# A change to a kernel

A Trainium2 kernel in raw Bass. Each change is traced through the code before it is run; then its result is given, and at the end why.

## The inputs

From the reference program:

~~~python
D_MODEL = 1024
BATCH = 1
SEQ = 256
DEPTH = 2
GRID_W = 64
CTX_LEN = 256
N_MIXERS = 2
N_ATTN_LAYERS = (DEPTH + 1) // 2
N_LRU_LAYERS = DEPTH // 2
HEAD_DIM = 64
N_HEADS = 16
N_KV_HEADS = 4
GROUP = N_HEADS // N_KV_HEADS
WINDOW = 128
ATTN_BLOCK = 128
ROPE_THETA = 10000.0
D_RNN = 1280
LRU_BLOCKS = 16
LRU_BLOCK_W = D_RNN // LRU_BLOCKS
CONV_W = 4
CONV_LEFT = 2
LRU_C = 8.0
N_EXPERTS = 64
TOP_K = 8
N_GROUPS = 8
TOPK_GROUPS = 4
D_EXPERT = 256
ROUTED_SCALE = 2.5
MOE_BLOCK = 128
RMS_EPS = 1e-6
kernel_name = 'hybrid_swa_sink_rglru_moe_dit'
~~~

The reference program's inputs, by name, type and shape:

~~~text
x: float32 [1, 256, 1024]
c: float32 [1, 1024]
ctx: float32 [1, 256, 1024]
c_ctx: float32 [1024]
ada_w: float32 [2, 1024, 6144]
ada_b: float32 [2, 6144]
norm1_g: float32 [2, 1024]
norm2_g: float32 [2, 1024]
attn_w_qkv: float32 [1, 1024, 1536]
attn_w_o: float32 [1, 1024, 1024]
attn_sink: float32 [1, 16]
lru_w_in: float32 [1, 1024, 2560]
lru_conv_w: float32 [1, 4, 1280]
lru_conv_b: float32 [1, 1280]
lru_wa: float32 [1, 2, 16, 80, 80]
lru_ba: float32 [1, 2, 1280]
lru_wx: float32 [1, 2, 16, 80, 80]
lru_bx: float32 [1, 2, 1280]
lru_lam: float32 [1, 2, 1280]
lru_w_out: float32 [1, 1280, 1024]
moe_router_w: float32 [2, 1024, 64]
moe_router_bias: float32 [2, 64]
moe_w_gate: float32 [2, 64, 1024, 256]
moe_w_up: float32 [2, 64, 1024, 256]
moe_w_down: float32 [2, 64, 256, 1024]
shared_w_gate: float32 [2, 1024, 256]
shared_w_up: float32 [2, 1024, 256]
shared_w_down: float32 [2, 256, 1024]
final_g: float32 [1024]
~~~

## The kernel

This version passes the check below. Parts that the changes do not touch are left out, as marked.

~~~python
import math
import concourse.bass as bass
from concourse import mybir
from contextlib import ExitStack
F32 = mybir.dt.float32
BF16 = mybir.dt.bfloat16
F32R = mybir.dt.float32r
I32 = mybir.dt.int32
U32 = mybir.dt.uint32
ALU = mybir.AluOpType
ACT = mybir.ActivationFunctionType
AX = mybir.AxisListType
P = 128
D = 1024
KD = D // P
SEQ = 256
CTX = 256
TOK = SEQ + CTX
LAT_TILES = SEQ // P
TILES = TOK // P
NMOD = 6
SH1, SC1, GATE1, SH2, SC2, GATE2 = range(NMOD)
# ... lines 23 to 26 left out
KV = 4
GROUP = HEADS // KV
HD = 64
QD = HEADS * HD
# ... lines 31 to 33 left out
SCALE = HD ** -0.5
NEG = -1e30
RNN = 1280
RB = 16
RW = RNN // RB
NB = RNN // P
HT = P // 2
def gate_tiles():
    tiles = []
    for j in range(RNN // HT):
        first, last = HT * j // RW * RW, (HT * j + HT - 1) // RW * RW + RW - 1
        tiles += [(j, k) for k in range(first // P, last // P + 1)]
    return tiles
GATE_TILES = gate_tiles()
# ... lines 48 to 73 left out
FIELD = {}
# ... lines 75 to 80 left out
    def __init__(self, eng, sem):
        self.eng, self.sem, self.n = eng, sem, 0
# ... lines 83 to 88 left out
class Core:
    def __init__(self, nc, stack, ins, table, out):
        self.nc, self.stack, self.ins, self.out = nc, stack, ins, out
        self.table_dram = table
        self.mod_rows = nc.dram_tensor("mod_rows", (2, 2, NMOD * D), F32, kind="Internal").ap()
        self.h2_rows = nc.dram_tensor("h2_rows", (TOK, D), F32, kind="Internal").ap()
        self.y_rows = nc.dram_tensor("y_rows", (TOK * TOPK, D), F32, kind="Internal").ap()
        self.mod_layer = 0
        self.sems = []
    def sem(self, name):
        self.sems.append(self.nc.alloc_semaphore(name=name))
        return self.sems[-1]
# ... lines 101 to 106 left out
    def mod_slots(self, first, n):
        return self.mods[:, first:first + n, :] if first < 8 else self.mods_rest[:, first - 8:first - 8 + n, :]
    def mod(self, t, m):
        return self.mod_slots(MOD_SLOT[self.mod_layer][t // LAT_TILES][m], 1)[:, 0, :]
    def mod_source(self, layer, stream, a, b):
        rows = self.mod_rows[layer, stream, a * D:b * D]
        return rows.partition_broadcast(P).rearrange("p (m d) -> p m d", d=D)
# ... lines 114 to 116 left out
class AdaGroups:
    W = 2 * D
    TILES = 4
    def __init__(self, g, tag, groups, bank, w, row, gains):
        self.g, self.groups, self.bank, self.bufs = g, groups, bank, len(w)
        self.count = len(groups) * KD
        self.w, self.row, self.gains = w, row, gains
        bufs = self.bufs
        self.w_in = [g.sem(f"{tag}_w_in{i}") for i in range(bufs)]
        self.small, self.used, self.added = g.sem(tag + "_small"), g.sem(tag + "_used"), g.sem(tag + "_added")
        self.ready, self.stored = g.sem(tag + "_ready"), g.sem(tag + "_stored")
    def scaled(self, n):
        part = self.groups[n][1]
# ... lines 130 to 132 left out
    def load_small(self, q):
        ins = self.g.ins
        for n, (layer, part) in enumerate(self.groups):
            for j in range(self.TILES):
                c0 = part * self.W + j * 512
# ... lines 138 to 143 left out
    def load(self, q, m):
        n, k = divmod(m, KD)
        layer, part = self.groups[n]
        if m >= self.bufs:
            q.wait_ge(self.used, m - self.bufs + 1)
        src = self.g.ins["ada_w"][layer].rearrange("(p k) n -> p k n", k=KD)[:, k, part * self.W:(part + 1) * self.W]
        q.dma_start(self.w[m % self.bufs], src).then_inc(self.w_in[m % self.bufs], 16)
    def project(self, pe, m):
        n, k = divmod(m, KD)
        if k == 0 and n:
            pe.wait_ge(self.added, n)
        pe.wait_ge(self.w_in[m % self.bufs], 16 * (m // self.bufs + 1))
        for j in range(self.TILES):
            last = pe.matmul(self.g.ps[32 * j:32 * j + 32, self.bank, :], self.g.cs[:, k, :], self.w[m % self.bufs][:, j * 512:(j + 1) * 512],
                             start=(k == 0), stop=(k == KD - 1))
        last.then_inc(self.used, 1)
    def finish(self, dve, n):
        dve.wait_ge(self.small, 16 * self.smalls())
        dve.wait_ge(self.used, KD * (n + 1))
        dve.tensor_tensor(self.row[:, n, :], self.g.ps[:, self.bank, :], self.row[:, n, :], ALU.add).then_inc(self.added, 1)
        dve.wait_ge(self.added, n + 1)
        if self.scaled(n):
            r = self.scaled(n)[0]
            dve.scalar_tensor_tensor(self.row[r, n, :], self.row[r, n, :], 1.0, self.gains[r, :], ALU.add, ALU.mult).then_inc(self.ready, 1)
        else:
            dve.sem_inc(self.ready, 1)
    def store(self, q, n):
        layer, part = self.groups[n]
        q.wait_ge(self.ready, n + 1)
        for s in range(2):
            for j in range(self.TILES):
                c0 = part * self.W + j * 512
                q.dma_start(self.g.mod_rows[layer, s:s + 1, c0:c0 + 512], self.row[32 * j + s:32 * j + s + 1, n, :]).then_inc(self.stored, 16)
    def wait_stored(self, q, n):
        q.wait_ge(self.stored, 16 * 2 * self.TILES * (n + 1))
def ada_phase(g):
    nc, ins = g.nc, g.ins
    with ExitStack() as st:
        sb = lambda n, s, d=F32: st.enter_context(nc.sbuf_tensor(n, s, d))
# ... lines 183 to 186 left out
        mod_in, x_in, consts = g.sem("mod_in0"), g.sem("x_in"), g.sem("consts")
        norm = NormRows(g, "n1", lambda t: g.mod(t, SH1), lambda t: g.mod(t, SC1))
        with nc.Block() as block:
            @block.sync
            def _(sp):
# ... lines 192 to 197 left out
                for stream in range(2):
                    sp.dma_start(g.mod_slots(2 * stream, 2), g.mod_source(0, stream, SH1, SC1 + 1)).then_inc(mod_in, 16)
# ... lines 200 to 206 left out
            def _(act):
# ... lines 208 to 213 left out
                for t in range(TILES):
                    norm.act(act, t)
            @block.tensor
            def _(pe):
                pe.wait_ge(c_silu, 2)
                for m in range(ada.count):
                    ada.project(pe, m)
            @block.vector
            def _(dve):
# ... lines 223 to 227 left out
                dve.tensor_copy(g.ident_bf[:], g.ident)
                dve.tensor_copy(g.mask_bf[:], g.field("mask"))
                dve.tensor_copy(g.before_bf[:], g.field("before"))
                ada.finish(dve, 0)
# ... lines 232 to 238 stand in the diff
        self.g, self.shift, self.gain = g, shift, gain
        self.squared, self.rooted = g.sem(tag + "_squared"), g.sem(tag + "_rooted")
        self.steps, self.ready = g.sem(tag + "_steps"), g.sem(tag + "_ready")
    def act(self, act, t):
        g = self.g
        act.activation(g.junk[:], g.x[:, t, :], ACT.Square, accum_out=g.sumsq[:, t:t + 1]).then_inc(self.squared, 1)
        act.wait_ge(self.squared, t + 1)
        act.activation(g.root[:, t:t + 1], g.sumsq[:, t:t + 1], ACT.Sqrt, bias=g.eps[:, 0:1], scale=1.0 / D).then_inc(self.rooted, 1)
    def dve(self, dve, t):
        g, h = self.g, self.g.h[:, t, :]
# ... lines 249 to 254 stand in the diff
            return
        rows.then_inc(self.steps, 1)
        dve.wait_ge(self.steps, 2 * t + 2)
        dve.tensor_tensor(h, h, self.shift(t), ALU.add).then_inc(self.ready, 1)
def qkv_phase(g, qT, kT, v):
    nc, ins = g.nc, g.ins
    PAIRS = HEADS // 2
    CH = 256
    NCH = QKV // CH
    HALF_Q = QD // 2
    with ExitStack() as st:
        sb = lambda n, s, d=F32: st.enter_context(nc.sbuf_tensor(n, s, d))
        h_hi = sb("n1_h_hi", [P, KD, TOK], F32R)
        h_lo = sb("n1_h_lo", [P, KD, TOK], F32R)
        w_hi = sb("qkv_w_hi", [P, 2, KD, CH], F32R)
        w_lo = sb("qkv_w_lo", [P, 2, KD, CH], F32R)
        w = qT[:].rearrange("p m c -> p (m c)").rearrange("p (q k c) -> p q k c", q=2, c=CH)
        qk = sb("qk", [P, TILES, QD + KVD])
        rot = g.h[:, 0, 0:CH]
        wide = lambda a: a.rearrange("p m d -> p (m d)")
        ada = AdaGroups(g, "ada1", [(0, 1), (0, 2)], 5, [wide(g.mods[:, 0:2, :]), wide(g.mods[:, 2:4, :]), wide(g.h[:, 2:4, :])],
                        g.h[:, 1, :].rearrange("p (n c) -> p n c", c=512), g.h[:, 0, 512:1024])
        g.mod_in = g.sem("mod_in1")
        w_ready = [g.sem(f"qkv_w_ready{q}") for q in range(2)]
# ... lines 279 to 281 left out
        hturned, h_high, h_split, hi_s, lo_s = (g.sem("qkv_" + n) for n in ("hturned", "h_high", "h_split", "hi_s", "lo_s"))
        projected, chain_s, kz = g.sem("qkv_projected"), g.sem("qkv_chain"), g.sem("k_zeroed")
        evac_a, evac_v = g.sem("qkv_evac_act"), g.sem("qkv_evac_dve")
        turned, turned_a, turned_v = g.sem("qk_turned"), g.sem("qk_turned_act"), g.sem("qk_turned_dve")
        jobs = [(c, t) for c in range(NCH) for t in range(TILES)]
        BANKS = 3
# ... lines 288 to 292 left out
        chunks = [("q", m) for m in range(PAIRS)] + [("k", m) for m in range(KV // 2)]
        def evacuated(eng, n):
            eng.wait_ge(evac_v if on_dve(n) else evac_a, count(n, on_dve(n)))
        with nc.Block() as block:
            @block.sync
            def _(sp):
                src = ins["attn_w_qkv"][0].rearrange("(p k) n -> p k n", k=KD)
                for n, (c, k0, k1) in enumerate(parts):
                    if c >= 2:
                        sp.wait_ge(lo_s, part_of(c - 2) + 1 if c > 2 else WPARTS)
                    done = w_first[n] if c == 0 else w_ready[c % 2]
                    if c < NCH - 2:
                        half, a = divmod(c, 2)
                        for s in range(2):
                            c0 = half * HALF_Q + s * (HALF_Q // 2) + a * (CH // 2)
                            sp.dma_start(w[:, c % 2, k0:k1, s * (CH // 2):(s + 1) * (CH // 2)],
                                         src[:, k0:k1, c0:c0 + CH // 2]).then_inc(done, 16)
                    else:
                        sp.dma_start(w[:, c % 2, k0:k1, :], src[:, k0:k1, c * CH:(c + 1) * CH]).then_inc(done, 16)
# ... lines 312 to 322 left out
            def _(act):
                def rows_high(t):
                    act.wait_ge(hturned, t + 1)
                    for b in range(2):
                        act.activation(h_hi[:, 4 * b:4 * b + 4, t * P:(t + 1) * P],
                                       g.ps[:, b, :].rearrange("p (k c) -> p k c", c=P), ACT.Copy).then_inc(h_high, 1)
                def weights_high(n):
                    c, k0, k1 = parts[n]
                    if c == 0:
                        act.wait_ge(w_first[n], 32)
                    else:
                        act.wait_ge(w_ready[c % 2], chunk_loaded(c))
                    if c >= 2:
                        act.wait_ge(projected, TILES * (c - 1))
                    act.activation(w_hi[:, c % 2, k0:k1, :], w[:, c % 2, k0:k1, :], ACT.Copy).then_inc(hi_s, 1)
# ... lines 338 to 344 left out
                for n, (c, t) in enumerate(jobs):
                    if not on_dve(n):
                        act.wait_ge(projected, n + 1)
                        dst = v[:, t, :] if c == NCH - 1 else qk[:, t, c * CH:(c + 1) * CH]
# ... lines 349 to 356 left out
            def _(dve):
                chain = Chain(dve, chain_s)
                def rows_low(t):
                    for b in range(2):
                        dve.wait_ge(h_high, 2 * t + b + 1)
                        part = (slice(None), slice(4 * b, 4 * b + 4), slice(t * P, (t + 1) * P))
                        dve.tensor_tensor(h_lo[part], g.ps[:, b, :].rearrange("p (k c) -> p k c", c=P),
                                          h_hi[part].bitcast(F32), ALU.subtract).then_inc(h_split, 1)
                def weights_low(n):
                    c, k0, k1 = parts[n]
                    dve.wait_ge(hi_s, n + 1)
                    dve.tensor_tensor(w_lo[:, c % 2, k0:k1, :], w[:, c % 2, k0:k1, :],
                                      w_hi[:, c % 2, k0:k1, :].bitcast(F32), ALU.subtract).then_inc(lo_s, 1)
# ... lines 370 to 379 left out
                for n, (c, t) in enumerate(jobs):
# ... lines 381 to 385 left out
                    c0, s0 = (FIELD[f][0] + t * HD for f in ("rope_c", "rope_s"))
# ... lines 387 to 416 left out
            def _(pe):
# ... lines 418 to 447 left out
                for m, (kind, i) in enumerate(chunks):
                    if m >= 2:
                        pe.wait_ge(turned_a if m % 2 else turned_v, m // 2)
                    for t in range(TILES):
                        src = qk[:, t, (QD if kind == "k" else 0) + i * P:(QD if kind == "k" else 0) + (i + 1) * P]
                        last = pe.transpose(g.ps[:, 6 + m % 2, t * P:(t + 1) * P], src, g.ident)
                    last.then_inc(turned, 1)
def attention_phase(g, qT, kT, v, o):
    nc, ins = g.nc, g.ins
# ... lines 457 to 461 left out
    with ExitStack() as st:
        sb = lambda n, s, d=F32: st.enter_context(nc.sbuf_tensor(n, s, d))
# ... lines 464 to 472 left out
        turned, evac_a, evac_v, mixed = g.sem("prob_turned"), g.sem("probT_act"), g.sem("probT_dve"), g.sem("mixed")
        chain_s, o_evac, sink_arg, sink_exp = g.sem("att_chain"), g.sem("o_evac"), g.sem("sink_arg"), g.sem("sink_exp")
        HALF = HEADS // 2
        with nc.Block() as block:
# ... lines 477 to 522 left out
            def _(dve):
# ... lines 524 to 538 left out
                def copy(w):
                    dve.wait_ge(turned, w + 1)
# ... lines 541 to 543 left out
                    dve.tensor_copy(probT[:, w % 2, k0:TOK], g.ps[:, T_BANK + w % 2, k0:TOK]).then_inc(evac_v, 1)
# ... lines 545 to 558 left out
            def _(act):
                def copy(w):
                    act.wait_ge(turned, w + 1)
# ... lines 562 to 564 left out
                    act.activation(probT[:, w % 2, k0:TOK], g.ps[:, T_BANK + w % 2, k0:TOK], ACT.Copy).then_inc(evac_a, 1)
                def sink_terms(n):
                    t, hs = n // 2, slice(n % 2 * HALF, (n % 2 + 1) * HALF)
                    act.wait_ge(sink_arg, n + 1)
                    act.activation(sinkexp[:, t, hs], sinkexp[:, t, hs], ACT.Exp).then_inc(sink_exp, 1)
                for u in range(len(units) + AHEAD):
                    if u < len(units):
# ... lines 572 to 575 left out
                        if u >= S_BANKS:
                            act.wait_ge(turned, u - S_BANKS + 1)
                        act.activation(prob[:, u % S_BANKS, k0:TOK], g.ps[:, u % S_BANKS, k0:TOK], ACT.Exp,
                                       bias=nbias[:, t, hd:hd + 1], scale=SCALE, accum_out=rowsum[:, t, hd:hd + 1]).then_inc(exped, 1)
# ... lines 580 to 584 left out
def project_phase(g, tag, w_dram, kp, nk, tiles, srcT=None, src=None, spare=None):
    rows = kp if srcT is None else srcT.shape[0]
    nc = g.nc
    with ExitStack() as st:
        sb = lambda n, s, d=F32: st.enter_context(nc.sbuf_tensor(n, s, d))
        w = sb(tag + "_w", [rows, nk, D])
        if srcT is None:
# ... lines 592 to 598 stand in the diff
        hturned, hT_done = g.sem(tag + "_hturned"), g.sem(tag + "_hT_done")
        g.h_stored, g.h_stores = h_stored, tiles
        norm = NormRows(g, tag + "_n2", lambda t: g.mod(t, SH2), lambda t: g.mod(t, SC2))
        turned_a, turned_v = g.sem(tag + "_turned_act"), g.sem(tag + "_turned_dve")
        gated_s, added = g.sem(tag + "_gated_s"), g.sem(tag + "_added")
# ... lines 604 to 610 left out
        with nc.Block() as block:
# ... lines 612 to 615 left out
            def _(pool):
                if rows > kp:
                    pad(pool, 1)
                if ada:
                    ada.load_small(pool)
                    for m in range(ada.count):
                        ada.load(pool, m)
# ... lines 623 to 625 left out
            def _(sp):
                for i in range(nk // WG):
                    if rows > kp:
                        sp.wait_ge(padded[i % 2], i // 2 + 1)
                    sp.dma_start(w[0:kp, WG * i:WG * (i + 1), :], w_dram[:, WG * i:WG * (i + 1), :]).then_inc(w_ready[i], 16)
                for t in range(tiles):
                    sp.wait_ge(norm.ready, t + 1)
                    sp.dma_start(g.h2_rows[t * P:(t + 1) * P, :], g.h[:, t, :]).then_inc(h_stored, 16)
            @block.tensor
            def _(pe):
                def turn_rows(t):
                    pe.wait_ge(norm.ready, t + 1)
# ... lines 638 to 641 left out
                    last.then_inc(hturned, 1)
                if src is not None:
                    for t in range(tiles):
# ... lines 645 to 649 left out
                        last.then_inc(turned, 1)
                for t in range(tiles):
# ... lines 652 to 656 left out
                    for k in range(nk):
                        if t == 0 and k % WG == 0:
                            pe.wait_ge(w_ready[k // WG], 16)
# ... lines 660 to 717 left out
class Routes:
    def __init__(self, sb, layer, tiles):
        n = f"l{layer}_"
        self.slot = sb(n + "slot", [P, tiles, EXPERTS])
        self.entry = sb(n + "entry", [P, tiles, EXPERTS, 3 * PIECES], BF16)
        self.expert = sb(n + "expert", [1, NBMAX], I32)
        self.count = sb(n + "count", [1, 1], I32)
class UnitRoutes:
    def __init__(self, sb, tiles):
        self.slot = sb("l0_slot", [P, tiles, EXPERTS])
        self.entry = sb("l0_entry", [P, tiles, EXPERTS, 3 * PIECES], BF16)
        self.owner = sb("l0_owner", [1, 2, NU], I32)
        self.count = sb("l0_count", [1, 1], I32)
class UnitWeights:
    def __init__(self, g, sb, routes):
        self.routes = routes
        self.wgu = sb("m0_wgu", [P, 2, 2, 2, KD, FE])
        self.wd = g.mods[:].rearrange("p m d -> p (m d)").rearrange("p (q s j d) -> p q s j d", q=2, s=2, d=D)
        self.gate_in, self.up_in, self.down_in = ([g.sem(f"m0_{n}_in{i}") for i in range(3)] for n in ("gate", "up", "down"))
        self.gate_w, self.up_w = (g.ins[n][0].rearrange("e (p k) f -> e p k f", k=KD) for n in ("moe_w_gate", "moe_w_up"))
        self.down_w = g.ins["moe_w_down"][0].rearrange("e (p j) d -> e p j d", j=KF)
# ... lines 739 to 760 left out
    def __init__(self, g, sb, layer):
        ins, tag = g.ins, f"m{layer}_"
        self.wgu = sb(tag + "wgu", [P, 2, 2, 2, KD, FE])
        self.wd = sb(tag + "wd", [P, 2, KF, D])
        self.gate_in, self.up_in = ([g.sem(f"{tag}{n}_in{q}") for q in range(2)] for n in ("gate", "up"))
        self.down_in = g.sem(f"{tag}down_in")
        self.gate_w, self.up_w = (ins[n][layer].rearrange("e (p k) f -> e p k f", k=KD) for n in ("moe_w_gate", "moe_w_up"))
        self.down_w = ins["moe_w_down"][layer].rearrange("e (p j) d -> e p j d", j=KF)
# ... lines 769 to 784 left out
    nc, ins = g.nc, g.ins
    tag = f"r{layer}"
    E, S = EXPERTS, slots_of(tiles)
    full = tiles * P // S
    with ExitStack() as st:
        sb = lambda n, s, d=F32: st.enter_context(nc.sbuf_tensor(f"{tag}_{n}", s, d))
        sem = lambda n: g.sem(f"{tag}_{n}")
# ... lines 792 to 822 left out
        turned, hidT_s, y_done, gated_s = sem("hid_turned"), sem("hidT_s"), sem("y_done"), sem("gated_s")
# ... lines 824 to 918 left out
                tok0 = g.field("tok")[:, 0:1, None].to_broadcast([P, tiles, E])
# ... lines 920 to 1001 left out
    nc, ins = g.nc, g.ins
    layer, tag = 0, "r0"
# ... lines 1004 to 1007 left out
        sb = lambda n, s, d=F32: st.enter_context(nc.sbuf_tensor(f"{tag}_{n}", s, d))
        sem = lambda n: g.sem(f"{tag}_{n}")
# ... lines 1010 to 1048 left out
        turned, hidT_s, y_done, gated_s = sem("hid_turned"), sem("hidT_s"), sem("y_done"), sem("gated_s")
# ... lines 1050 to 1154 left out
                tok0 = g.field("tok")[:, 0:1, None].to_broadcast([P, tiles, E])
# ... lines 1156 to 1160 left out
                dve.tensor_scalar(number[:], g.field("tok", E)[:, 0:1], 1.0, None, ALU.add).then_inc(number_s, 1)
# ... lines 1162 to 1285 left out
def unit_phase(g, tiles, routes, weights):
# ... lines 1287 to 1290 left out
    with ExitStack() as st:
        sb = lambda n, s, d=F32: st.enter_context(nc.sbuf_tensor(f"{tag}_{n}", s, d))
        sem = lambda n: g.sem(f"{tag}_{n}")
# ... lines 1294 to 1303 left out
        zeroed, issue = sem("zeroed"), sem("issue")
# ... lines 1305 to 1309 left out
        GU, YB, XB, HT, MB = 0, 1, 3, 5, 6
# ... lines 1311 to 1417 left out
                def project(bufs, a, loaded, count, done):
                    pe.wait_ge(loaded, count)
                    pe.sem_inc(issue, 1)
                    for k in range(KD):
                        for s in range(2):
                            last = pe.matmul(g.ps[half[s], GU, a * FE:(a + 1) * FE], xT[:, k, half[s]], wgu[:, bufs[s][0], bufs[s][1], a, k, :],
                                             start=(k == 0), stop=(k == KD - 1))
                    last.then_inc(done, 1)
# ... lines 1426 to 1521 left out
def expert_pair_phase(g, layer, tiles, routes, weights, total):
    nc = g.nc
    tag = f"m{layer}"
    S = slots_of(tiles)
    last_token = tiles * P - 1
    half = (slice(0, S), slice(S, 2 * S))
    with ExitStack() as st:
        sb = lambda n, s, d=F32: st.enter_context(nc.sbuf_tensor(f"{tag}_{n}", s, d))
        sem = lambda n: g.sem(f"{tag}_{n}")
# ... lines 1531 to 1544 left out
        gathered, zeroed, issue = sem("gathered"), sem("zeroed"), sem("issue")
# ... lines 1546 to 1550 left out
        put_done, added, far_s = sem("put_done"), sem("added"), sem("far_s")
# ... lines 1552 to 1560 left out
        with nc.Block() as block:
# ... lines 1562 to 1611 left out
            def _(pe):
# ... lines 1613 to 1643 left out
                def project(q, r, a, loaded, done, inside=None):
                    pe.wait_ge(loaded[q], 32 * r + 32)
                    pe.sem_inc(issue, 1)
                    for k in range(KD):
                        if k == KD // 2 and inside:
                            inside()
                        for s in range(2):
                            last = pe.matmul(g.ps[half[s], GU, a * FE:(a + 1) * FE], xT[:, k, half[s]], wgu[:, q, s, a, k, :],
                                             start=(k == 0), stop=(k == KD - 1))
                    last.then_inc(done, 1)
# ... lines 1654 to 1695 left out
            def _(act):
# ... lines 1697 to 1699 left out
                def step(i):
# ... lines 1701 to 1708 left out
                    act.activation(y_hi[:], g.ps[:, YB:YB + 2, :].rearrange("p a b -> p (a b)"), ACT.Copy).then_inc(y_high, 1)
# ... lines 1710 to 1716 left out
            def _(dve):
# ... lines 1718 to 1741 left out
                def add(i, n):
                    t, half_of_d = jobs[n]
                    part = total[:, t, half_of_d * 512:(half_of_d + 1) * 512]
                    dve.wait_ge(put_done, J * i + n + 1)
                    dve.tensor_tensor(part, part, g.ps[:, TB, :], ALU.add).then_inc(added, 1)
                def step(i):
# ... lines 1748 to 1764 left out
                    dve.tensor_tensor(y_lo[:], g.ps[:, YB:YB + 2, :].rearrange("p a b -> p (a b)"), y_hi[:].bitcast(F32), ALU.subtract).then_inc(y_low, 1)
# ... lines 1766 to 1773 left out
                dve.memset(total, 0.0).then_inc(added, 1)
                tokens(0)
                turns = rounds(dve)
                step(0)
                with dve.Fori(0, turns) as m:
                    step(2 * m + 1)
# ... lines 1780 to 1785 stand in the diff
    H = D // 2
    KH = TOPK // 2
    jobs = [(t, part) for t in range(tiles) for part in range(2)]
    with ExitStack() as st:
        sb = lambda n, s, d=F32: st.enter_context(nc.sbuf_tensor(f"{tag}_{n}", s, d))
        rows = sb("rows", [P, 4, KH, D])
        total = sb("total", [P, 2, D])
        rows_in = [g.sem(f"{tag}_rows_in{q}") for q in range(4)]
# ... lines 1794 to 1826 stand in the diff
                    pe.wait_ge(rows_in[2 * (t % 2)], 16 * (t // 2 + 1))
                    if t >= 2:
                        pe.wait_ge(merged, t - 1)
                    for k in range(KH):
                        for n in range(2):
                            last = pe.matmul(g.ps[:, 2 * (t % 2) + n, :], g.ident, rows[:, 2 * (t % 2), k, n * H:(n + 1) * H],
# ... lines 1833 to 1835 left out
            def _(act):
                for t in range(tiles):
                    act.wait_ge(added, t + 1)
                    norm.act(act, t)
            @block.vector
            def _(dve):
                for t in range(tiles):
# ... lines 1843 to 1849 left out
                    dve.tensor_tensor(sums, g.ps[:, 2 * (t % 2):2 * (t % 2) + 2, :].rearrange("p a b -> p (a b)"), sums, ALU.add).then_inc(merged, 1)
                    dve.wait_ge(merged, t + 1)
                    dve.tensor_tensor(sums, sums, gate2[t], ALU.mult).then_inc(scaled, 1)
# ... lines 1853 to 1859 stand in the diff
    nc = g.nc
    with ExitStack() as st:
        gain = st.enter_context(nc.sbuf_tensor("fin_gain", [P, D], F32))
        gain_in, stored = g.sem("fin_gain_in"), g.sem("fin_stored")
        scaled, added = g.sem("fin_scaled"), g.sem("fin_added")
        norm = NormRows(g, "nf", None, lambda t: gain[:])
        with nc.Block() as block:
            @block.sync
            def _(sp):
                sp.dma_start(gain[:], g.ins["final_g"].partition_broadcast(P)).then_inc(gain_in, 16)
                for t in range(tiles):
                    sp.wait_ge(norm.ready, t + 1)
                    sp.dma_start(g.out[0, t * P:(t + 1) * P, :], g.h[:, t, :]).then_inc(stored, 16)
                sp.wait_ge(stored, 16 * tiles)
            @block.scalar
            def _(act):
                for t in range(tiles):
                    act.wait_ge(added, t + 1)
                    norm.act(act, t)
            @block.vector
            def _(dve):
                for t in range(tiles):
                    dve.tensor_tensor(total[:, t, :], total[:, t, :], g.mod(t, GATE2), ALU.mult).then_inc(scaled, 1)
                    dve.wait_ge(scaled, t + 1)
                    dve.tensor_tensor(g.x[:, t, :], g.x[:, t, :], total[:, t, :], ALU.add).then_inc(added, 1)
                dve.wait_ge(gain_in, 16)
                for t in range(tiles):
                    norm.dve(dve, t)
BA, BX, LAM, CW, CB = 0, 2, 4, 6, 10
# ... lines 1889 to 1895 stand in the diff
    chunks = len(outs) * P // CH
    per_chunk = CH // P
    with ExitStack() as st:
        sb = lambda n, s, d=F32: st.enter_context(nc.sbuf_tensor(n, s, d))
        h_hi = sb("n3_h_hi", [P, KD, TOK], F32R)
        h_lo = sb("n3_h_lo", [P, KD, TOK], F32R)
# ... lines 1902 to 1916 stand in the diff
                    r0, r1 = max(RW * n, P * k), min(RW * n + RW, P * k + P)
                    c0, c1 = max(RW * n, HT * j), min(RW * n + RW, HT * j + HT)
                    if r0 < r1:
                        q.dma_start(dst[r0 - P * k:r1 - P * k, :, s, c0 - HT * j:c1 - HT * j],
                                    ins[name][0, :, n, r0 - RW * n:r1 - RW * n, c0 - RW * n:c1 - RW * n].rearrange("d c f -> c d f")).then_inc(landed, 16)
        pieces = sum(max(RW * n, P * k) < min(RW * n + RW, P * k + P) for j, k in GATE_TILES
                     for n in range(HT * j // RW, (HT * j + HT - 1) // RW + 1))
# ... lines 1924 to 1938 stand in the diff
                for i, name in enumerate(("lru_ba", "lru_bx", "lru_lam")):
                    pool.dma_start(praw[2 * NB * i:2 * NB * (i + 1), :], ins[name][0].rearrange("d (n c) -> (d n) c", c=P)).then_inc(par_in, 16)
# ... lines 1941 to 1947 stand in the diff
                gate_weights(pool, wx, "lru_wx", wx_in)
                pool.wait_ge(wx_in, 16 * pieces)
            @block.tensor
            def _(pe):
                for t in range(TILES):
# ... lines 1953 to 1991 stand in the diff
                    ps = g.ps[:, n % BANKS, 0:TOK if main else SEQ]
                    if main:
                        q = i % 2
# ... lines 1995 to 1999 left out
                        act.activation(upad[:, q, :, LEFT:LEFT + SEQ], ps.rearrange("p (s c) -> p s c", s=2), ACT.Copy).then_inc(evac, 1)
                        act.wait_ge(evac, n + 1)
                        act.activation(uc[:, i, :].rearrange("p (s c) -> p s c", s=2), upad[:, q, :, 0:SEQ], ACT.Identity,
                                       bias=col(CB, i), scale=col(CW, i)).then_inc(tap0, 1)
                    else:
                        act.activation(gate[:, i, :], ps, ACT.Gelu_apprx_tanh).then_inc(evac, 1)
                    if n + SPLIT < len(outs):
                        weights_high(n + SPLIT)
# ... lines 2008 to 2028 stand in the diff
                for n, (main, i) in enumerate(outs):
                    if main:
                        q = i % 2
                        dve.wait_ge(tap0, i + 1)
                        u = uc[:, i, :].rearrange("p (s c) -> p s c", s=2)
                        for j in range(1, TAPS):
                            tap = dve.scalar_tensor_tensor(u, upad[:, q, :, j:j + SEQ], col(CW + j, i), u, ALU.mult, ALU.add)
# ... lines 2036 to 2038 left out
                    if n + LOW < len(outs):
                        weights_low(n + LOW)
def lru_scan_phase(g, par, uc, gate, hsum, wa, wx):
    nc, ins = g.nc, g.ins
# ... lines 2043 to 2049 left out
    with ExitStack() as st:
        sb = lambda n, s, d=F32: st.enter_context(nc.sbuf_tensor("ls_" + n, s, d))
        sem = lambda n: g.sem("ls_" + n)
# ... lines 2053 to 2055 left out
        r = g.mods[:].rearrange("p m d -> p (m d)").rearrange("p (n c) -> p n c", c=TOK)[:, 0:SLOTS, :]
        bu = sb("bu", [P, SLOTS, TOK])
        a = sb("a", [P, SLOTS, TOK])
# ... lines 2059 to 2069 left out
        with nc.Block() as block:
# ... lines 2071 to 2095 left out
            def _(act):
                act.activation(z[:], lam, ACT.Abs).then_inc(acts, 1)
                act.wait_ge(acts, 1)
                act.activation(z[:], z[:], ACT.Exp, scale=-1.0).then_inc(zs, 1)
# ... lines 2100 to 2197 left out
def backbone(nc, ins, table, out):
    with ExitStack() as stack:
        g = Core(nc, stack, ins, table, out)
        sb = lambda n, s, d=F32: stack.enter_context(nc.sbuf_tensor(n, s, d))
        g.table = sb("table", [P, TABLE_W])
        g.x = sb("x_stream", [P, TILES, D])
        g.ident_bf, g.before_bf, g.ones_bf = (sb(n, [P, P], BF16) for n in ("ident_bf", "before_bf", "ones_bf"))
        g.mask_bf = sb("mask_bf", [P, LAT_TILES * SEQ], BF16)
        g.ones = sb("ones", [P, P])
        g.eps = sb("eps", [P, 1])
        g.ps = stack.enter_context(nc.psum_tensor("ps", [P, 8, 512], F32))
        g.cs = sb("c_silu", [P, KD, 32])
        g.ident = g.field("ident")
        g.h = sb("h", [P, TILES, D])
# ... lines 2212 to 2217 stand in the diff
            turned = ExitStack()
            with ExitStack() as att:
                sb = lambda n, s, d=F32: att.enter_context(nc.sbuf_tensor(n, s, d))
                qT = sb("qT", [P, HEADS // 2, TOK])
                kT = sb("kT", [P, KV // 2, 2, TOK])
# ... lines 2223 to 2226 left out
                g.turned_rows(turned, "hT0", TILES)
                project_phase(g, "ao", ins["attn_w_o"][0].rearrange("(p k) n -> p k n", k=KD), P, KD, TILES, src=o, spare=(qT, kT, v))
            with ExitStack() as moe:
# ... lines 2230 to 2233 left out
                turned.close()
# ... lines 2235 to 2237 left out
        with ExitStack() as layer:
            turned = ExitStack()
            with ExitStack() as lru:
                sb = lambda n, s, d=F32: lru.enter_context(nc.sbuf_tensor(n, s, d))
                hsum = sb("hsum", [P, NB, SEQ])
                with ExitStack() as inner:
                    sb = lambda n, s, d=F32: inner.enter_context(nc.sbuf_tensor(n, s, d))
                    par = sb("par", [P, 11 * NB])
                    uc = sb("uc", [P, NB, TOK])
                    gate = sb("gate", [P, NB, SEQ])
                    wa, wx = (sb(n, [P, 2, len(GATE_TILES), HT]) for n in ("gates_wa", "gates_wx"))
# ... lines 2249 to 2264 left out
def shape_table():
# ... lines 2266 to 2285 left out
    for layer, tiles in enumerate((TILES, LAT_TILES)):
# ... lines 2287 to 2290 left out
    nf = HD // 4
    inv = np.exp(f(-math.log(ROPE_THETA)) * np.arange(nf, dtype=f) / f(nf)).astype(f)
    tok = np.arange(SEQ)
# ... lines 2294 to 2301 left out
def kernel(**inputs):
# ... lines 2303 to 2307 left out
    arrays, ins = {}, {}
    for name in _INS:
        a = _np.ascontiguousarray(inputs[name])
        arrays[f"in_{name}"] = a
        ins[name] = nc.dram_tensor(f"in_{name}", a.shape, _mybir.dt.from_np(a.dtype), kind="ExternalInput").ap()
    arrays["in_table"] = shape_table()
    table = nc.dram_tensor("in_table", arrays["in_table"].shape, F32, kind="ExternalInput").ap()
# ... lines 2315 to 2318 left out
~~~

## The check

Each version is built for the chip and then run in the instruction-level simulator with its race detector on. The run must end, and the outputs must be finite and agree with the reference within bounds. A version can fail by a data race, a semaphore race, a deadlock, NaN or inf, wrong values, a read of memory that it has not written, or a refusal by the build. The simulator fills memory that was never written with NaN and refuses most reads of bytes that still belong to an earlier tile. The race detector takes semaphore waits and drains, with what follows from them, as order. Queue order serves between TensorE's matmuls and transposes, except in the row-tile case below; on another engine it does not order a compute instruction's write after an earlier compute instruction's read, whatever the distance. It also counts as data races, when nothing orders them, two engines on one PSUM bank and 32-partition quadrant, reads included; two matmuls from different row tiles of one tiling mode into one bank and quadrant; and two Pool instructions in which different Q7 cores both read or both write the same 16 partitions, the cores being counted from each operand's start partition. A wait on an engine's compute instruction covers its earlier compute instructions. Most reads of SBUF or PSUM bytes last written under another tensor's name are refused, padding included.

## Change 1, to the kernel above

~~~diff
--- before.py
+++ after.py
@@ -232,7 +232,7 @@
                 dve.wait_ge(mod_in, 32)
                 for t in range(TILES):
                     norm.dve(dve, t)
-MOD_LOADS1 = [(0, 0, 0, 2), (6, 1, 0, 2), (2, 0, 2, 6)]
+MOD_LOADS1 = [(2, 0, 2, 6)]
 MOD_SLOT = [([0, 1, 4, 5, 8, 9], [2, 3, 6, 7, 10, 11]), ([0, 1, 2, 3, 4, 5], [6, 7])]
 class NormRows:
     def __init__(self, g, tag, shift, gain):
@@ -249,6 +249,9 @@
         dve.wait_ge(self.rooted, t + 1)
         dve.reciprocal(g.rstd[:, t:t + 1], g.root[:, t:t + 1]).then_inc(self.steps, 1)
         dve.wait_ge(self.steps, 2 * t + 1 if self.shift else t + 1)
+        if self.gain is None:
+            dve.tensor_scalar(h, g.x[:, t, :], g.rstd[:, t:t + 1], None, ALU.mult).then_inc(self.ready, 1)
+            return
         rows = dve.scalar_tensor_tensor(h, g.x[:, t, :], g.rstd[:, t:t + 1], self.gain(t), ALU.mult, ALU.mult)
         if self.shift is None:
             rows.then_inc(self.ready, 1)
@@ -592,7 +595,7 @@
             srcT = sb(tag + "_srcT", [P, KD, tiles * P])
         gated = src[:, 0:2, :] if src is not None else sb(tag + "_gated", [P, 2, D])
         WG = 2
-        late_mods = MOD_LOADS1[2:] if g.mod_layer else []
+        late_mods = MOD_LOADS1 if g.mod_layer else []
         mod_in = g.sem(tag + "_mod_in")
         w_ready = [g.sem(f"{tag}_w_ready{i}") for i in range(nk // WG)]
         turned, done, h_stored = g.sem(tag + "_turned"), g.sem(tag + "_done"), g.sem(tag + "_h_stored")
@@ -1780,6 +1783,16 @@
                     step(2 * m + 2)
                 for n in range(J):
                     add(2 * turns, n)
+class LruWeights:
+    CH = 2 * P
+    RAW = 4
+    def __init__(self, g):
+        self.src = g.ins["lru_w_in"][0].rearrange("(p k) n -> p k n", k=KD)
+        self.w = g.mods[:].rearrange("p m d -> p (m d)").rearrange("p (q k c) -> p q k c", q=self.RAW, c=self.CH)
+        self.ready = [g.sem(f"li_w_ready{q}") for q in range(self.RAW)]
+    def load(self, sp, c):
+        c0 = (RNN + c * self.CH) % (2 * RNN)
+        sp.dma_start(self.w[:, c % self.RAW, :, :], self.src[:, :, c0:c0 + self.CH]).then_inc(self.ready[c % self.RAW], 16)
 def combine_phase(g, layer, tiles):
     nc = g.nc
     tag = f"c{layer}"
@@ -1794,33 +1807,23 @@
         summed, pe_summed, scaled = g.sem(f"{tag}_summed"), g.sem(f"{tag}_pe_summed"), g.sem(f"{tag}_scaled")
         halved, merged = g.sem(f"{tag}_halved"), g.sem(f"{tag}_merged")
         src = g.y_rows[0:tiles * P * TOPK, :].rearrange("(t p k) d -> t p k d", p=P, k=TOPK)
-        added, mod_in, stored = g.sem(f"{tag}_added"), g.sem(f"{tag}_mod_in"), g.sem(f"{tag}_stored")
+        added = g.sem(f"{tag}_added")
+        g.lru_in = LruWeights(g)
         gate2 = [g.mod(t, GATE2) for t in range(tiles)]
-        if layer == 0:
-            g.mod_layer = 1
-            norm = NormRows(g, "n3", lambda t: g.mod(t, SH1), lambda t: g.mod(t, SC1))
-        else:
-            gain = sb("gain", [P, D])
-            norm = NormRows(g, "nf", None, lambda t: gain[:])
+        g.mod_layer = 1
+        norm = NormRows(g, "n3", None, None)
+        g.mcol_in = g.sem("n3_mcol_in")
         with nc.Block() as block:
             @block.sync
             def _(sp):
-                def load_mods():
-                    for dst, stream, a, b in MOD_LOADS1[0:2]:
-                        sp.dma_start(g.mod_slots(dst, b - a), g.mod_source(1, stream, a, b)).then_inc(mod_in, 16)
+                for stream in range(2):
+                    sp.dma_start(g.mcol[:, stream, :, :], g.mod_rows[1, stream, 0:2 * D].rearrange("(m p k) -> p m k", p=P, k=KD)).then_inc(g.mcol_in, 16)
                 for n, (t, part) in enumerate(jobs):
                     if n >= 4:
                         sp.wait_ge(pe_summed if part == 0 else summed, t - 1)
                     sp.dma_start(rows[:, n % 4, :, :], src[t][:, part * KH:(part + 1) * KH, :]).then_inc(rows_in[n % 4], 16)
-                    if n == 1 and layer == 0:
-                        load_mods()
-                    if n == 1 and layer == 1:
-                        sp.dma_start(gain[:], g.ins["final_g"].partition_broadcast(P)).then_inc(mod_in, 16)
-                if layer == 1:
-                    for t in range(tiles):
-                        sp.wait_ge(norm.ready, t + 1)
-                        sp.dma_start(g.out[0, t * P:(t + 1) * P, :], g.h[:, t, :]).then_inc(stored, 16)
-                    sp.wait_ge(stored, 16 * tiles)
+                for c in range(LruWeights.RAW):
+                    g.lru_in.load(sp, c)
             @block.tensor
             def _(pe):
                 for t in range(tiles):
@@ -1853,7 +1856,6 @@
                     dve.wait_ge(scaled, t + 1)
                     dve.tensor_tensor(g.x[:, t, :], g.x[:, t, :], sums, ALU.add).then_inc(added, 1)
                     if t:
-                        dve.wait_ge(mod_in, 32 if layer == 0 else 16)
                         norm.dve(dve, t - 1)
                 norm.dve(dve, tiles - 1)
 def finish_phase(g, tiles, total):
@@ -1889,7 +1891,7 @@
 def lru_in_phase(g, par, uc, gate, hsum, wa, wx):
     nc, ins = g.nc, g.ins
     CH = 2 * P
-    RAW, SPLIT, LOW, BANKS = 4, 3, 2, 4
+    RAW, SPLIT, LOW, BANKS = LruWeights.RAW, 3, 2, 4
     PAD = SEQ + TAPS - 1
     PAR = 96 + 14
     outs = [(True, n) for n in range(NB)] + [(False, n) for n in range(NB)]
@@ -1902,15 +1904,21 @@
         w_hi = sb("lru_w_hi", [P, SPLIT, KD, P], F32R)
         w_lo = sb("lru_w_lo", [P, LOW, KD, P], F32R)
         praw = sb("lru_praw", [PAR, P])
-        w = g.mods[:].rearrange("p m d -> p (m d)").rearrange("p (q k c) -> p q k c", q=RAW, c=CH)
+        w, w_ready = g.lru_in.w, g.lru_in.ready
+        hm = g.h[:].rearrange("p t d -> p (t d)").rearrange("p (k c) -> p k c", k=KD)
+        mod_a, mod_v = g.sem("li_mod_act"), g.sem("li_mod_dve")
         upad = hsum[:].rearrange("p n c -> p (n c)")[:, 0:4 * PAD].rearrange("p (q s c) -> p q s c", q=2, s=2)
-        w_ready = [g.sem(f"li_w_ready{q}") for q in range(RAW)]
         hturned, h_high, h_split, hi_s, lo_s = (g.sem("li_" + n) for n in ("hturned", "h_high", "h_split", "hi_s", "lo_s"))
         par_in, par_turned, par_s = g.sem("li_par_in"), g.sem("li_par_turned"), g.sem("li_par_s")
         done, evac, padz, chain_s = g.sem("li_done"), g.sem("li_evac"), g.sem("li_padz"), g.sem("li_chain")
         conv, tap0, zeroed, wa_in, wx_in = (g.sem("li_" + n) for n in ("conv", "tap0", "zeroed", "wa_in", "wx_in"))
         col = lambda s, n: par[:, s * NB + n:s * NB + n + 1]
         raw = lambda n: w[:, n // per_chunk % RAW, :, n % per_chunk * P:(n % per_chunk + 1) * P]
+        def turned(s, k):
+            return g.ps[:, 4 * s + k // 4:4 * s + 4:2, k % 4 * P:(k % 4 + 1) * P]
+        def mod_rows_of(s, k):
+            return hm[:, k, s * SEQ:(s + 1) * SEQ]
+        ACT_FIRST = [0, 4, 1, 5, 2, 6, 3, 7]
         def gate_weights(q, dst, name, landed):
             for s, (j, k) in enumerate(GATE_TILES):
                 for n in range(HT * j // RW, (HT * j + HT - 1) // RW + 1):
@@ -1924,15 +1932,11 @@
         with nc.Block() as block:
             @block.sync
             def _(sp):
-                src = ins["lru_w_in"][0].rearrange("(p k) n -> p k n", k=KD)
-                for c in range(chunks):
-                    if c >= RAW:
-                        sp.wait_ge(lo_s, per_chunk * (c - RAW + 1))
-                    c0 = (RNN + c * CH) % (2 * RNN)
-                    sp.dma_start(w[:, c % RAW, :, :], src[:, :, c0:c0 + CH]).then_inc(w_ready[c % RAW], 16)
-                    if c == RAW - 1:
-                        sp.wait_ge(zeroed, 1)
-                        gate_weights(sp, wa, "lru_wa", wa_in)
+                sp.wait_ge(zeroed, 1)
+                gate_weights(sp, wa, "lru_wa", wa_in)
+                for c in range(RAW, chunks):
+                    sp.wait_ge(lo_s, per_chunk * (c - RAW + 1))
+                    g.lru_in.load(sp, c)
                 sp.wait_ge(wa_in, 16 * pieces)
             @block.gpsimd
             def _(pool):
@@ -1941,7 +1945,7 @@
                 pool.dma_start(praw[CW * NB:(CW + TAPS) * NB, :], ins["lru_conv_w"][0].rearrange("j (n c) -> (j n) c", c=P)).then_inc(par_in, 16)
                 pool.dma_start(praw[CB * NB:(CB + 1) * NB, :], ins["lru_conv_b"][0].rearrange("(n c) -> n c", c=P)).then_inc(par_in, 16)
                 pool.memset(upad, 0.0).then_inc(padz, 1)
-                pool.wait_ge(h_split, 2 * TILES)
+                pool.wait_ge(h_split, 2 * KD)
                 pool.memset(wa[:], 0.0).then_inc(zeroed, 1)
                 pool.memset(wx[:], 0.0).then_inc(zeroed, 1)
                 pool.wait_ge(zeroed, 2)
@@ -1953,39 +1957,52 @@
                     for k in range(KD):
                         last = pe.transpose(g.ps[:, 2 * t + k // 4, (k % 4) * P:(k % 4 + 1) * P], g.h[:, t, k::KD], g.ident)
                     last.then_inc(hturned, 1)
-                pe.wait_ge(h_split, 2 * TILES)
+                def project(n, tok):
+                    pe.wait_ge(lo_s, n + 1)
+                    for k in range(KD):
+                        for m, (wp, h) in enumerate(((w_hi, h_hi), (w_hi, h_lo), (w_lo, h_hi))):
+                            last = pe.matmul(g.ps[:, n % BANKS, tok], wp[:, n % (LOW if m == 2 else SPLIT), k, :], h[:, k, tok],
+                                             start=(k == 0 and m == 0), stop=(k == KD - 1 and m == 2))
+                    return last
+                for s in range(2):
+                    pe.wait_ge(h_split, KD * (s + 1))
+                    for n in range(LOW):
+                        last = project(n, slice(s * SEQ, (s + 1) * SEQ))
+                        if s == 1:
+                            last.then_inc(done, 1)
                 for n, (main, i) in enumerate(outs):
-                    width = TOK if main else SEQ
-                    pe.wait_ge(lo_s, n + 1)
                     if n >= BANKS:
                         pe.wait_ge(evac, n - BANKS + 1)
-                    for k in range(KD):
-                        for m, (wp, h) in enumerate(((w_hi, h_hi), (w_hi, h_lo), (w_lo, h_hi))):
-                            last = pe.matmul(g.ps[:, n % BANKS, 0:width], wp[:, n % (LOW if m == 2 else SPLIT), k, :], h[:, k, 0:width],
-                                             start=(k == 0 and m == 0), stop=(k == KD - 1 and m == 2))
-                    last.then_inc(done, 1)
+                    if n >= LOW:
+                        project(n, slice(0, TOK if main else SEQ)).then_inc(done, 1)
                     if n == 0:
                         pe.wait_ge(par_in, 80)
                         pe.transpose(g.ps[:, 7, 0:PAR], praw[:], g.ident[0:PAR, 0:PAR]).then_inc(par_turned, 1)
             @block.scalar
             def _(act):
-                def rows_high(t):
-                    act.wait_ge(hturned, t + 1)
-                    for b in range(2):
-                        act.activation(h_hi[:, 4 * b:4 * b + 4, t * P:(t + 1) * P],
-                                       g.ps[:, 2 * t + b, :].rearrange("p (k c) -> p k c", c=P), ACT.Copy).then_inc(h_high, 1)
+                def rows_high(s):
+                    act.wait_ge(hturned, 2 * s + 2)
+                    for k in range(KD):
+                        if k // 4 == 1:
+                            act.activation(mod_rows_of(s, k).rearrange("p (t c) -> p t c", t=2), turned(s, k), ACT.Identity,
+                                           bias=g.mcol[:, s, 0, k:k + 1], scale=g.mcol[:, s, 1, k:k + 1]).then_inc(mod_a, 1)
+                    for k in ACT_FIRST:
+                        if k // 4 == 1:
+                            act.wait_ge(mod_a, 4 * s + k - 3)
+                        else:
+                            act.wait_ge(mod_v, 4 * s + k + 1)
+                        act.activation(h_hi[:, k, s * SEQ:(s + 1) * SEQ], mod_rows_of(s, k), ACT.Copy).then_inc(h_high, 1)
                 def weights_high(n):
                     c = n // per_chunk
                     act.wait_ge(w_ready[c % RAW], 16 * (c // RAW + 1))
                     if n >= SPLIT:
                         act.wait_ge(done, n - SPLIT + 1)
                     act.activation(w_hi[:, n % SPLIT, :, :], raw(n), ACT.Copy).then_inc(hi_s, 1)
+                weights_high(0)
+                act.wait_ge(g.mcol_in, 32)
                 rows_high(0)
+                weights_high(1)
                 rows_high(1)
-                weights_high(0)
-                rows_high(2)
-                rows_high(3)
-                weights_high(1)
                 weights_high(2)
                 for n, (main, i) in enumerate(outs):
                     act.wait_ge(done, n + 1)
@@ -2008,21 +2025,26 @@
             @block.vector
             def _(dve):
                 chain = Chain(dve, chain_s)
-                def rows_low(t):
-                    for b in range(2):
-                        dve.wait_ge(h_high, 2 * t + b + 1)
-                        part = (slice(None), slice(4 * b, 4 * b + 4), slice(t * P, (t + 1) * P))
-                        dve.tensor_tensor(h_lo[part], g.ps[:, 2 * t + b, :].rearrange("p (k c) -> p k c", c=P),
-                                          h_hi[part].bitcast(F32), ALU.subtract).then_inc(h_split, 1)
+                def rows_low(s):
+                    dve.wait_ge(hturned, 2 * s + 2)
+                    for k in range(4):
+                        dve.tensor_scalar(mod_rows_of(s, k).rearrange("p (t c) -> p t c", t=2), turned(s, k),
+                                          g.mcol[:, s, 1, k:k + 1], g.mcol[:, s, 0, k:k + 1], ALU.mult, ALU.add).then_inc(mod_v, 1)
+                    for n, k in enumerate(ACT_FIRST):
+                        dve.wait_ge(h_high, KD * s + n + 1)
+                        part = (slice(None), k, slice(s * SEQ, (s + 1) * SEQ))
+                        dve.tensor_tensor(h_lo[part], mod_rows_of(s, k), h_hi[part].bitcast(F32), ALU.subtract).then_inc(h_split, 1)
                 def weights_low(n):
                     dve.wait_ge(hi_s, n + 1)
                     if n >= LOW:
                         dve.wait_ge(done, n - LOW + 1)
                     dve.tensor_tensor(w_lo[:, n % LOW, :, :], raw(n), w_hi[:, n % SPLIT, :, :].bitcast(F32), ALU.subtract).then_inc(lo_s, 1)
-                for t in range(TILES):
-                    rows_low(t)
-                for n in range(LOW):
-                    weights_low(n)
+                dve.wait_ge(g.mcol_in, 32)
+                weights_low(0)
+                for s in range(2):
+                    rows_low(s)
+                    if s == 0:
+                        weights_low(1)
                 dve.wait_ge(par_turned, 1)
                 dve.tensor_copy(par[:], g.ps[:, 7, 0:PAR]).then_inc(par_s, 1)
                 dve.wait_ge(par_s, 1)
@@ -2212,6 +2234,7 @@
         g.junk = sb("squares", [P, D], BF16)
         g.sumsq, g.root, g.rstd = (sb(n, [P, TILES]) for n in ("sumsq", "root", "rstd"))
         g.mods = sb("mods", [P, 8, D])
+        g.mcol = sb("n3_mcol", [P, 2, 2, KD])
         with ExitStack() as layer:
             g.mods_rest = layer.enter_context(nc.sbuf_tensor("mods_rest", [P, 4, D], F32))
             ada_phase(g)
~~~

### Trace

1. The hunks, in order.
- `MOD_LOADS1` shrinks to the load of slots 2..5. `MOD_SLOT` is unchanged.
- `NormRows.dve` gains a branch for `gain is None` that writes `h = x * rstd`.
- `project_phase` takes all of `MOD_LOADS1` for `late_mods`.
- The new class `LruWeights` holds a view over all of `g.mods` and four semaphores.
- `combine_phase` drops its layer-1 branches, loads `g.mcol` and issues four LRU weight loads. It also drops `mod_in`.
- `lru_in_phase` takes `w` and `w_ready` from `g.lru_in`. It adds the view `hm` over `g.h`, `mod_a`/`mod_v`, and a modulation of the transposed rows from PSUM.
- Its sync queue starts at chunk 4. Pool waits for `h_split` 2*KD.
- PE runs outputs 0 and 1 in two token halves. ACT and DVE get new orders.
- `backbone` allocates `g.mcol`, 2*2*8*4 = 128 bytes per partition.

2. Do the late modulation rows still arrive? `MOD_LOADS1[2:]` was `(2, 0, 2, 6)`, and the new whole list is that same tuple. `late_mods` is therefore the same data into the same slots.

3. The norm branch. The reciprocal adds 1 to `steps`, and with `shift` None the wait is `t + 1`: 1 at t=0, 4 at t=3. The new branch adds nothing to `steps`, so the counts match. `dve.tensor_scalar(h, g.x[:, t, :], g.rstd[:, t:t + 1], None, ALU.mult)` has one SBUF tensor and a [P,1] pointer scalar, which is legal. The read of `g.x[:, t, :]` follows `added`, through ACT's wait on `added`, then `squared`, then `rooted`. Removing the `mod_in` wait takes no order from it.

4. Do the weight loads in `combine_phase` overwrite something still read there? `gate2` is taken while the layer is 0, so its slots are 9 and 11. `mod_slots` sends slots of 8 and above to `mods_rest`. The view `w` needs 4*8*256 = 8192 elements, exactly `mods` (8*1024). The printed combine code has no reader of `g.mods`. How the previous phase's last reads of `wd` end is partly left out.

5. The `mcol` layout. Source element (m, p, k) is `m*1024 + p*8 + k`. The transposes take `g.h[:, t, k::KD]`, so partition p of block k holds column p*8+k, which agrees. m=0 is the shift and m=1 is the scale row, into which `finish` has folded one-plus and the gain. ACT uses bias m=0 and scale m=1, while DVE multiplies by m=1 and adds m=0. Two DMAs give 32, and both ACT and DVE wait for 32.

6. Weight semaphores. Chunks 0..3 put 16 on each of the four. Chunk 4 waits for `lo_s >= 2`, so raw outputs 0 and 1 have been read by ACT (through `hi_s`) and by DVE. `weights_high(8)` then waits for 32 on semaphore 0. The last chunk, 9, waits for `lo_s >= 12`. These counts hold together.

7. PSUM banks. Transpose t writes banks 2t and 2t+1. `turned(0, k)` gives banks 0,2 for k<4 and 1,3 for k>=4; `turned(1, k)` gives 4,6 and 5,7. DVE takes k<4 and ACT k>=4, so the two never share a bank. With `hturned >= 2`, banks 0..3 are written while PE may be on 4..7. Output 0 in half 0 goes to bank 0 after `h_split >= 8`, which follows all half-0 reads by both engines. No bank conflict appears here.

8. The new destination is `hm`, an alias of `g.h`. Is `g.h` still being read when it is written? `hm` splits the flat 4096 columns as k*512+c, so `mod_rows_of(s, k)` covers flat columns k*512+s*256 through the next 255. `g.h[:, t, :]` covers t*1024 through t*1024+1023. For s=0:
- k=0: 0..255, tile 0.
- k=2: 1024..1279, tile 1.
- k=3: 1536..1791, tile 1.
- k=4: 2048..2303, tile 2.
- k=5: 2560..2815, tile 2.
- k=6: 3072..3327, tile 3.
- k=7: 3584..3839, tile 3.

The DVE writes, k<4, lie in tiles 0 and 1. The ACT writes, k=4..7, lie in tiles 2 and 3.

9. What orders those ACT writes after PE's reads of tiles 2 and 3? `rows_high(0)` begins with `act.wait_ge(hturned, 2 * s + 2)`, which is 2. PE does `last.then_inc(hturned, 1)` once per tile, so 2 covers tiles 0 and 1 only. PE's transposes of tiles 2 and 3 read `g.h[:, t, k::KD]` and raise it to 3 and 4. ACT's earlier waits are `w_ready[0] >= 16` in `weights_high(0)` and `mcol_in >= 32`. Both come from DMAs issued in the combine phase, which know nothing of these transposes. ACT waits for `mod_v` only after the four modulation writes, and DVE itself has waited only for `hturned >= 2`. No chain reaches `hturned` 3 or 4. ACT's k=4 write to 2048..2303 and PE's read of the same bytes at t=2 are unordered, as are k=6 and k=7 against t=3. The engines run their own streams and the Trainium skill orders them only through semaphores.

10. Could timing hide it? ACT spends time on `weights_high(0)`, so the transposes may usually finish first and the values could be right. The detector takes waits as order, and none exists. If ACT did win, tile 2 would be transposed from overwritten columns.

11. The second half. `rows_high(1)` waits for `hturned >= 4`, so its writes follow every transpose. `rows_low(1)` waits for 4 too.

12. The handshakes. `mod_a` is waited for at 1..4 and then 5..8. `mod_v` is waited for at 1..4 and then 5..8. `h_high` runs to 16 in `ACT_FIRST` order on both sides. DVE does `weights_low(0)`, `rows_low(0)`, `weights_low(1)`; ACT does `weights_high(0)`, `rows_high(0)`, `weights_high(1)`. PE needs `lo_s` 1 and 2 plus `h_split` 8, all of which come without PE. No cycle appears.

13. Accumulation in two halves. Output 0 finishes columns 0..255, then opens 256..511 in the same bank with `start`. This clears bits and leaves data, and the first group is already closed. `done` rises once each for outputs 0 and 1 at s=1, then from n=2 in the loop, so the counts stay one per output.

14. Weighing. Build, shapes, semaphore counts and PSUM look sound. The fault is the wait of 2 in `rows_high(0)`, whose ACT writes for k=4..7 land in tiles 2 and 3 of `g.h` with nothing ordering them after PE's transposes. The missing order holds on every schedule, while wrong values need ACT to win. The forecast is a data race on `g.h` between ACT and PE.

Verdict before the run: it fails with a data race (chance of passing: 4 in 100).

### Result

The version failed with a data race.

~~~text
RaceCondition: Single-core race (core 0)
WRITE(h) without proper synchronization with prior op READ(h) which is PE instruction #4271, but this WRITE is only synchronized with PE instructions through #4270.
Prior Instruction I-6477 :  PE Matmult out=[dt.float32@ps_set+2048:[[4096, 128], [1, 128]]] in=[dt.float32@table_set:[[1781, 128], [1, 128]], dt.float32@h_set+2048:[[4096, 128], [8, 128]]] start_tensor_calc=True stop_tensor_calc=True is_transpose=True tile_size=(128, 128) tile_position=(0, 0) 
Current Instruction I-7069 : ACT Activation wait:S[li_hturned]>=2 out=[dt.float32@h_set+2048:[[4096, 128], [1, 256]]] in=[dt.float32@ps_set+512:[[4096, 128], [1024, 2], [1, 128]], dt.float32@n3_mcol_set+4:[[32, 128], [1, 1]], dt.float32@n3_mcol_set+12:[[32, 128], [1, 1]], 0] func=ActivationFunctionType.Identity  update:S[li_mod_act]++1
~~~

## Trying a fix

Step 9 found this fault. I-7069 is the ACT write for k=4, at `S[li_hturned]>=2`; I-6477, PE #4271, is a tile 2 transpose reading `h_set+2048`. ACT must wait for all four tiles, while DVE's k<4 writes stay in tiles 0 and 1, so its wait suffices.

~~~diff
--- before.py
+++ after.py
@@ -1982,5 +1982,5 @@
             def _(act):
                 def rows_high(s):
-                    act.wait_ge(hturned, 2 * s + 2)
+                    act.wait_ge(hturned, TILES)
                     for k in range(KD):
                         if k // 4 == 1:
~~~

With `hturned` at 4, every read of `g.h` by the transposes precedes ACT's first write into `hm`. PE's transpose loop waits for nothing from ACT or DVE, so the larger count adds no cycle, and for s=1 the value is unchanged. The remaining risk is a second fault hidden so far, such as the two-half accumulation in one bank or an alias with a left-out line. The printed counts speak against one. Chance of passing: 88 in 100.

The patched version passed the check.

The pass confirms the cause: the race on `h` is gone, and the patch cures the fault. It orders slightly more than needed, since ACT's writes for k=4 and k=5 need only `hturned` 3. DVE's wait needs no mending. The patched version was not run on a chip.

## Why change 1 failed

The rule that decides the case is that only semaphore waits and drains, with what follows from them, order two engines. The message reports that missing order, and the Trainium skill's page "Trainium Architecture — The Big Picture" calls unsynchronised access to the same memory a real hazard. Before the change nothing printed in this phase wrote `g.h`: `rows_high` and `rows_low` took PSUM straight into `h_hi` and `h_lo`, so a count per tile was enough. A chip could transpose overwritten rows if ACT got ahead; whether it would is not run.

The trace in hindsight. The forecast before the run was right, and steps 8 and 9 decided it.

Step 12 is false where it says of `lo_s` and `h_split` 8 "all of which come without PE". `h_split` 8 needs `rows_low(0)`, which waits for `hturned >= 2` from PE's transposes, and `lo_s` 2 comes from `weights_low(1)`, which follows it. PE issues those before its own waits, so there is still no cycle.

Step 9 lists k=4, 6 and 7; k=5 (2560 to 2815, tile 2) was unordered too.

Step 4 rested partly on left-out lines about the last reads of `wd`. The patched version keeps the early weight loads, the semaphore counts of step 6 and the two-half accumulation of step 13 as the change wrote them. Its pass supports those parts together, though no run tested one of them alone.

To carry over. When a result is written back over a buffer that another engine still reads tile by tile, map each destination slice to flat elements and check that the awaited count covers every source tile it overlaps, not only the tiles it was computed from.
